# A change to a kernel

A Trainium2 kernel in raw Bass. Each change is traced through the code before it is run; then its result is given, and at the end why.

## The inputs

From the reference program:

~~~python
D_MODEL = 1024
BATCH = 1
SEQ = 256
DEPTH = 2
DEC_BATCH = 1
DEC_SEQ = 1024
PAST_LEN = 256
GRID_W = 64
HEAD_DIM = 64
A_HEADS = 8
A_KV_HEADS = 2
A_GROUP = A_HEADS // A_KV_HEADS
A_WIDTH = A_HEADS * HEAD_DIM
B_HEADS = 4
B_QK_DIM = 32
B_V_DIM = 64
B_WIDTH = B_HEADS * B_V_DIM
C_HEADS = 4
C_DK = 32
C_DV = 64
C_WIDTH = C_HEADS * C_DV
GATE_RANK = 16
GLA_TAU = 16.0
CHUNK = 64
D_MIX = A_WIDTH + B_WIDTH + C_WIDTH
Q_BLOCK = 128
ROPE_THETA = 10000.0
EPS = 1e-6
IN_SIZES = (A_WIDTH, A_KV_HEADS * HEAD_DIM, A_KV_HEADS * HEAD_DIM,
            B_HEADS * 2 * B_QK_DIM, B_HEADS * 2 * B_QK_DIM, B_WIDTH,
            C_HEADS * C_DK, C_HEADS * C_DK, C_WIDTH, 2 * GATE_RANK, D_MIX)
IN_WIDTH = sum(IN_SIZES)
kernel_name = 'hybrid_diffusion_parallel_heads_step'
~~~

The reference program's inputs, by name, type and shape:

~~~text
x_prompt: float32 [1, 256, 1024]
x_sample: float32 [1, 1024, 1024]
c: float32 [1, 1024]
cache_a_k: float32 [1, 2, 2, 256, 64]
cache_a_v: float32 [1, 2, 2, 256, 64]
cache_b_k: float32 [1, 2, 4, 256, 64]
cache_b_v: float32 [1, 2, 4, 256, 64]
state_c_fwd: float32 [1, 2, 4, 32, 64]
state_c_bwd: float32 [1, 2, 4, 32, 64]
c_ctx: float32 [1024]
w_mod: float32 [2, 1024, 3072]
b_mod: float32 [2, 3072]
g_pre: float32 [2, 1024]
g_post: float32 [2, 1024]
w_in: float32 [2, 1024, 3104]
w_out: float32 [2, 1024, 1024]
a_q_gain: float32 [2, 64]
a_k_gain: float32 [2, 64]
b_lambda_q1: float32 [2, 32]
b_lambda_k1: float32 [2, 32]
b_lambda_q2: float32 [2, 32]
b_lambda_k2: float32 [2, 32]
b_out_gain: float32 [2, 64]
c_gate_w_fwd: float32 [2, 16, 128]
c_gate_b_fwd: float32 [2, 128]
c_gate_w_bwd: float32 [2, 16, 128]
c_gate_b_bwd: float32 [2, 128]
c_out_gain: float32 [2, 64]
~~~

## The kernel

This version passes the check below. Parts that the changes do not touch are left out, as marked.

~~~python
from contextlib import ExitStack
import concourse.bass as bass
from concourse import mybir
F32 = mybir.dt.float32
F32R = mybir.dt.float32r
ACT = mybir.ActivationFunctionType
ALU = mybir.AluOpType
AX_X = mybir.AxisListType.X
P = 128
D_MODEL = 1024
DEPTH = 2
SEQ, DEC_SEQ, PAST = 256, 1024, 256
# ... lines 13 to 15 left out
B_HEADS, B_QK, B_V = 4, 32, 64
C_HEADS, C_DK, C_DV = 4, 32, 64
RANK, TAU = 16, 16.0
EPS = 1e-6
ROPE_THETA = 10000.0
KD = D_MODEL // P
TS = DEC_SEQ // P
TP = SEQ // P
T = TS + TP
TOK = T * P
NB = 512
# ... lines 27 to 34 left out
RING = 12
STAGES = 4
def tile_rows(t):
    return slice(t * P, (t + 1) * P)
# ... lines 39 to 45 left out
class ProjectionFront:
    def __init__(self, nc, ctx, l, io, per, s):
        self.l, self.io, self.per, self.s = l, io, per, s
        self.stage = ctx.enter_context(nc.sbuf_tensor("w_stage", [P, STAGES, NB], F32))
        self.xs = ctx.enter_context(nc.sbuf_tensor("x_tiles", [P, 2, D_MODEL], F32))
        self.xn = ctx.enter_context(nc.sbuf_tensor("x_normed", [P, D_MODEL], F32))
        self.ss = ctx.enter_context(nc.sbuf_tensor("x_stats", [P, 3, T], F32))
        self.tp = [ctx.enter_context(nc.psum_tensor(f"h_tr{i}", [P, KD, P], F32)) for i in range(2)]
# ... lines 54 to 63 left out
    def load_w(self, sp, first, end):
        s = self.s
        for n in range(first, min(end, KD * len(BLOCKS))):
# ... lines 67 to 72 left out
    def square(self, act, t):
        s, ss = self.s, self.ss
        act.wait_ge(s[f"p_x{t % 2}"], 16 * (t // 2 + 1))
        if t:
            act.wait_ge(s["p_turned"], t)
        act.activation(self.xn[:, :], self.xs[:, t % 2, :], ACT.Square, accum_out=ss[:, 0, t:t + 1]).then_inc(s["p_sq"], 1)
        act.wait_ge(s["p_sq"], t + 1)
        act.activation(ss[:, 1, t:t + 1], ss[:, 0, t:t + 1], ACT.Sqrt, bias=self.per["eps"][:, :],
                       scale=1.0 / D_MODEL).then_inc(s["p_std"], 1)
    def norm_x(self, dve, t):
        s, ss = self.s, self.ss
        dve.wait_ge(s["p_std"], t + 1)
        dve.reciprocal(ss[:, 2, t:t + 1], ss[:, 1, t:t + 1]).then_inc(s["p_rstd"], 1)
        dve.wait_ge(s["p_rstd"], t + 1)
        dve.tensor_scalar(self.xn[:, :], self.xs[:, t % 2, :], ss[:, 2, t:t + 1], None, ALU.mult).then_inc(s["p_xn"], 1)
    def turn(self, pe, t):
        s = self.s
        pe.wait_ge(s["p_xn"], t + 1)
        if t >= 2:
            pe.wait_ge(s["p_h32"], t - 1)
        for k in range(KD):
            mm = pe.transpose(self.tp[t % 2][:, k, :], self.xn[:, k * P:(k + 1) * P], self.per["ident"][:, :])
# ... lines 95 to 109 stand in the diff
        lams = sb("mod_lams", [P, 4, B_QK])
        prod = sb("mod_prod", [P, 2, B_QK])
        dots = sb("mod_dots", [P, 2])
        lam_c = sb("mod_lam_c", [P, 2])
        mod = sb("mod_cols", [P, 2, NT])
        one_scale = sb("mod_one_scale", [P, 2, KD])
# ... lines 116 to 122 stand in the diff
        @block.sync
        def _(sp):
            def load_w(i):
                c, k0 = i // 2, (i % 2) * KH
                if i >= WST:
                    sp.wait_ge(s["m_lo"], i - WST + 1)
                src = io["w_mod"][bass.ds(l, 1), k0 * P:(k0 + KH) * P, c * NB:(c + 1) * NB]
                sp.dma_start(wst[:, i % WST, :, :], src.rearrange("a (k p) n -> p (a k) n", p=P)).then_inc(s[f"m_w{i % WST}"], 16)
            for i in range(WST):
                load_w(i)
            sp.dma_start(rows[0:NT, :], layer(io["b_mod"]).rearrange("a (m p) -> (a m) p", p=P)).then_inc(s["m_small"], 16)
            sp.dma_start(rows[NT:NT + KD, :], layer(io["g_pre"]).rearrange("a (m p) -> (a m) p", p=P)).then_inc(s["m_small"], 16)
            sp.dma_start(rows[NT + KD:, :], layer(io["g_post"]).rearrange("a (m p) -> (a m) p", p=P)).then_inc(s["m_small"], 16)
            for i, name in enumerate(("b_lambda_q1", "b_lambda_k1", "b_lambda_q2", "b_lambda_k2")):
                sp.dma_start(lams[:, i, :], layer(io[name]).broadcast_to([P, B_QK])).then_inc(s["m_small"], 16)
            for i, name in enumerate(("a_q_gain", "a_k_gain", "b_out_gain", "c_out_gain")):
                sp.dma_start(per["gains"][:, i, :], layer(io[name]).broadcast_to([P, HEAD_DIM])).then_inc(s["m_small"], 16)
            sp.dma_start(lam_c[:, :], layer(io["lam_consts"]).broadcast_to([P, 2])).then_inc(s["m_small"], 16)
            C = C_HEADS * C_DK
            gw = per["gate_w"]
            sp.dma_start(gw[0:RANK, 0:C], layer(io["c_gate_w_fwd"]).rearrange("a r c -> (a r) c")).then_inc(s["m_small"], 16)
            sp.dma_start(gw[RANK:2 * RANK, C:2 * C], layer(io["c_gate_w_bwd"]).rearrange("a r c -> (a r) c")).then_inc(s["m_small"], 16)
            sp.dma_start(gw[2 * RANK:2 * RANK + 1, 0:C], layer(io["c_gate_b_fwd"])).then_inc(s["m_small"], 16)
            sp.dma_start(gw[2 * RANK:2 * RANK + 1, C:2 * C], layer(io["c_gate_b_bwd"])).then_inc(s["m_small"], 16)
            for i in range(WST, 2 * CH):
                load_w(i)
            f.load_x(sp, 0)
            f.load_x(sp, 1)
            f.load_w(sp, 0, STAGES)
        @block.tensor
        def _(pe):
# ... lines 154 to 160 stand in the diff
                c = i // 2
                pe.wait_ge(s["m_lo"], i + 1)
                if i % 2 == 0 and c >= 2:
# ... lines 164 to 198 stand in the diff
            do = Chain(dve, s["m_dve"])
# ... lines 200 to 228 stand in the diff
            return ctx.enter_context(nc.sbuf_tensor(name, shape, dt))
        h_hi = sb("h_hi", [P, KD, TOK], F32R)
        h_lo = sb("h_lo", [P, KD, TOK], F32R)
        w_hi = sb("w_hi", [P, RING, NB], F32R)
        w_lo = sb("w_lo", [P, RING, NB], F32R)
        stage, tp = f.stage, f.tp
        h32 = sb("h32", [P, KD, P])
        zt = sb("z_raw", [P, 3, NB])
# ... lines 237 to 239 left out
        zp = [ctx.enter_context(nc.psum_tensor(f"z_acc{i}", [P, NB], F32)) for i in range(4)]
        block = ctx.enter_context(nc.Block())
        Zs, Us = io["Zs"], io["Us"]
        NW = KD * len(BLOCKS)
        def group(t):
            return 0 if t < TS else 1
        uses = []
        for b, (kind, _, _) in enumerate(BLOCKS):
# ... lines 248 to 253 left out
        first_use = {b: min(i for i, u in enumerate(uses) if u[0] == b) for b in range(len(BLOCKS))}
        last_use = {b: max(i for i, u in enumerate(uses) if u[0] == b) for b in range(len(BLOCKS))}
        U_USE0 = first_use[len(BLOCKS) - 2]
        def new_stores(slot, i):
            return sum(2 for j in range(slot, i, 3) if j % T >= TS and BLOCKS[j // T][1] > 0)
        def tok_block(tb):
            return slice(tb * NB, min((tb + 1) * NB, TOK))
# ... lines 261 to 267 left out
        def _(sp):
            def store_z(b, t):
# ... lines 270 to 272 left out
                sp.dma_start(Zs[tile_rows(t), c0:c0 + NB], zo[:, i % 3, :]).then_inc(s[f"p_out{i % 3}"], 16)
                if t >= TS:
                    rows = slice((t - TS) * P, (t - TS + 1) * P)
# ... lines 276 to 281 left out
            def store_u(b, t):
# ... lines 283 to 286 left out
                sp.dma_start(Us[tile_rows(t), c0:c0 + NB], zo[:, i % 3, :]).then_inc(s[f"p_out{i % 3}"], 16)
# ... lines 288 to 307 left out
        def _(pe):
            def product(i, acc, lhs, rhs, b, w_first):
# ... lines 310 to 312 left out
                for k in range(KD):
# ... lines 314 to 317 left out
                    parts = ((h_hi, w_hi), (h_hi, w_lo), (h_lo, w_hi))
                    for q, (hh, ww) in enumerate(parts):
                        w_ap, h_ap = ww[:, slot, rhs if not w_first else lhs], hh[:, k, lhs if not w_first else rhs]
                        mm = pe.matmul(acc, w_ap if w_first else h_ap, h_ap if w_first else w_ap,
                                       start=(k == 0 and q == 0), stop=(k == KD - 1 and q == 2))
                        if last and q == 2 and k < KD - 1:
                            mm.then_inc(s["p_wfree"], 1)
                if last:
                    mm.then_inc(s["p_acc"], 1)
                else:
                    mm.then_inc(s["p_acc"], 1)
            f.turn(pe, 1)
            for i, (b, what, j) in enumerate(uses):
                acc = zp[i % 4]
# ... lines 332 to 344 left out
        def _(act):
            def hi_h(t):
                act.wait_ge(s["p_h32"], t + 1)
                act.copy(h_hi[:, :, tile_rows(t)], h32[:, :, :]).then_inc(s["p_hhi"], 1)
            def hi_w(n):
# ... lines 350 to 353 left out
                act.copy(w_hi[:, n % RING, 0:cols], stage[:, n % STAGES, 0:cols]).then_inc(s["p_whi"], 1)
            def evacuate(i):
                b, what, j = uses[i]
                act.wait_ge(s["p_acc"], i + 1)
                acc = zp[i % 4]
                if what == "z":
# ... lines 360 to 366 left out
                    act.copy(zt[:, i % 3, :], acc[:, :]).then_inc(s["p_ev"], 1)
                elif what == "u":
                    q = Z_BLOCKS * T + i - U_USE0
                    act.wait_ge(s[f"p_out{q % 3}"], 16 * len(range(q % 3, q, 3)))
                    act.activation(zo[:, q % 3, :], acc[:, :], ACT.Silu).then_inc(s["p_ev"], 1)
                elif what == "cv":
                    act.copy(per["cv"][:, j, :], acc[:, 0:2 * P]).then_inc(s["p_ev"], 1)
                else:
                    tb = tok_block(j)
                    rows = 2 * RANK if what == "lr" else P
                    dst = per["lrT"] if what == "lr" else per["cqT"] if what == "cT0" else per["ckT"]
                    act.copy(dst[0:rows, tb], acc[0:rows, 0:tb.stop - tb.start]).then_inc(s["p_ev"], 1)
# ... lines 379 to 409 left out
        def _(pool):
            for n in range(NW):
                cols = BLOCKS[n // KD][2]
                pool.wait_ge(s["p_whi"], n + 1)
                pool.tensor_tensor(w_lo[:, n % RING, 0:cols], stage[:, n % STAGES, 0:cols],
                                   w_hi[:, n % RING, 0:cols].bitcast(F32), ALU.subtract).then_inc(s["p_wlo"], 1)
        @block.vector
        def _(dve):
# ... lines 418 to 424 left out
                    ins = dve.tensor_scalar(h32[:, k, :], tp[t % 2][:, k, :], per["h_scale"][:, g, k:k + 1],
                                            per["h_shift"][:, g, k:k + 1], ALU.mult, ALU.add)
                ins.then_inc(s["p_h32"], 1)
            def lo_h(t):
                dve.wait_ge(s["p_hhi"], t + 1)
                dve.tensor_tensor(h_lo[:, :, tile_rows(t)], h32[:, :, :], h_hi[:, :, tile_rows(t)].bitcast(F32),
                                  ALU.subtract).then_inc(s["p_h"], 1)
# ... lines 432 to 447 left out
            def head_sums(i):
# ... lines 449 to 454 left out
                dve.tensor_reduce(hst[:, i % 2, 0, 0:heads], heads_view(tm[:, 0, 0:w], heads), AX_X,
                                  ALU.add).then_inc(s["p_hss"], 1)
# ... lines 457 to 508 left out
CHUNK = 64
NC_S, NC_P = DEC_SEQ // CHUNK, SEQ // CHUNK
S_SLOTS = NC_S + 1 + NC_P + 1
def gla_block(nc, l, io, per, mid, att, s):
    CD, CV = C_HEADS * C_DK, C_HEADS * C_DV
    with ExitStack() as ctx:
        def sb(name, shape, dt=F32):
            return ctx.enter_context(nc.sbuf_tensor(name, shape, dt))
        def ps(name):
            return ctx.enter_context(nc.psum_tensor(name, [P, NB], F32))
        oa2 = mid["oa"][:, :, :].rearrange("p t c -> p (t c)").rearrange("p (x t c) -> p x t c", x=2, t=T)
        ob2 = mid["ob"][:, :, :, :].rearrange("p a t c -> p (a t c)").rearrange("p (x t c) -> p x t c", x=2, t=T)
        gate, soft = oa2[:, 0, :, :], oa2[:, 1, :, :]
# ... lines 522 to 530 left out
        post = sb("post_by_row", [2 * KD, P])
# ... lines 532 to 537 left out
        def slot0(t):
            return 0 if t < TS else NC_S + 1
        def step_of(d, t, c):
            n = 2 * (t if t < TS else t - TS) + c
            chunks = NC_S if t < TS else NC_P
            return n if d == 0 else chunks - 1 - n
        backward = list(range(TS - 1, -1, -1)) + list(range(T - 1, TS - 1, -1))
        @block.sync
        def _(sp):
# ... lines 547 to 549 left out
            for d, name in enumerate(("state_c_fwd", "state_c_bwd")):
# ... lines 551 to 554 left out
            sp.dma_start(io["Gs"].rearrange("g (k p) -> (g k) p", p=P), post[:, :]).then_inc(s["g_stored"], 16)
# ... lines 556 to 559 left out
            for d, name in enumerate(("new_state_c_fwd", "new_state_c_bwd")):
# ... lines 561 to 565 left out
        def _(pe):
            pe.transpose(tr_ps[0:2 * KD, 0:P], per["post"][:, :, :].rearrange("p g k -> p (g k)"), per["ident"][:, :]).then_inc(s["g_postT"], 1)
            for i in range(T // 2):
                if i >= 2:
                    pe.wait_ge(s["g_min"], i - 1)
                for t in (2 * i, 2 * i + 1):
                    mm = pe.matmul(cum_ps[i % 2][:, (t % 2) * 2 * CD:(t % 2 + 1) * 2 * CD], per["lrT"][:, tile_rows(t)],
                                   per["gate_w"][:, :], start=True, stop=True)
# ... lines 574 to 579 stand in the diff
                    mm = pe.matmul(cum_ps[t % 2][:, d * P:(d + 1) * P], gate[:, t, d * CD:(d + 1) * CD], per["tri"][:, d, :],
                                   start=True, stop=True)
                mm.then_inc(s["g_cum"], 1)
            running_sums(0)
            running_sums(1)
            for t in range(T):
                b = t % 2
                pe.wait_ge(s["g_mul"], t + 1)
# ... lines 588 to 591 left out
                for d in range(2):
                    mm = pe.transpose(tr_ps[:, d * P:(d + 1) * P], kt[:, b, 1, d, :], per["ident"][:, :])
                mm.then_inc(s["g_tr"], 1)
# ... lines 595 to 606 left out
                for c in range(2):
                    rows = slice(c * CHUNK, (c + 1) * CHUNK)
                    for d in range(2):
                        mm = pe.matmul(ds_ps[c][:, d * CV:(d + 1) * CV], k2t[rows, b, d, :], per["cv"][rows, t, :],
                                       start=True, stop=True)
                mm.then_inc(s["g_ds"], 1)
# ... lines 613 to 615 left out
                for h in range(C_HEADS):
                    cols = slice(h * C_DV, (h + 1) * C_DV)
                    for d in range(2):
                        mm = pe.matmul(o_ps[:, cols], am[:, b, d, h, :], per["cv"][:, t, cols], start=(d == 0), stop=(d == 1))
                mm.then_inc(s["g_o"], 1)
            for n, t in enumerate(backward):
# ... lines 622 to 626 left out
                for c in range(2):
                    for d in range(2):
                        mm = pe.matmul(cum_ps[n % 2][c * CHUNK:(c + 1) * CHUNK, 0:CV], qt[:, t, d, c * CHUNK:(c + 1) * CHUNK],
                                       st[:, d, slot0(t) + step_of(d, t, c), :], start=(d == 0), stop=(d == 1))
                mm.then_inc(s["g_inter"], 1)
        @block.gpsimd
        def _(pool):
            def blockdiag(t):
# ... lines 635 to 638 left out
                for d in range(2):
                    ins = pool.tensor_tensor(qbd[:, b, d, :, :], qt[:, t, d, :].unsqueeze(1).broadcast_to([P, C_HEADS, P]),
                                             per["bdmask"][:, :].unsqueeze(2).broadcast_to([P, C_HEADS, P]), ALU.mult)
# ... lines 642 to 647 left out
        @block.scalar
        def _(act):
            do = Chain(act, s["g_act"])
            act.wait_ge(s["g_postT"], 1)
            act.copy(post[:, :], tr_ps[0:2 * KD, 0:P]).then_inc(s["g_post"], 1)
            for i in range(T // 2):
                act.wait_ge(s["g_pre"], i + 1)
                act.activation(soft[:, 2 * i:2 * i + 2, :], cum_ps[i % 2][:, :].rearrange("p (t c) -> p t c", t=2),
# ... lines 656 to 662 stand in the diff
                if t >= 2:
                    act.wait_ge(s["g_mul"], t - 1)
                cum = cum_ps[b][:, 0:2 * P].rearrange("p (d i) -> p d i", d=2)
                act.activation(ex[:, b, 0, :, :], cum, ACT.Exp, scale=1.0 / TAU)
                act.activation(ex[:, b, 1, :, :], cum, ACT.Exp, scale=-1.0 / TAU)
                do(act.mul(lc[:, b, 0, :], cum[:, 0, CHUNK - 1::CHUNK], 1.0 / TAU))
                do(act.mul(lc[:, b, 1, :], cum[:, 1, 0::CHUNK], 1.0 / TAU))
                act.activation(el[:, t, :, :], lc[:, b, :, :], ACT.Exp)
                for d in range(2):
                    for c in range(2):
                        cols = slice(c * CHUNK, (c + 1) * CHUNK)
                        ins = act.activation(ex[:, b, 2, d, cols], cum[:, d, cols], ACT.Exp, scale=-1.0 / TAU,
                                             bias=lc[:, b, d, c:c + 1])
                ins.then_inc(s["g_exp"], 1)
            exps(0)
            for t in range(T):
# ... lines 679 to 684 left out
                act.copy(k2t[:, b, :, :], tr_ps[:, 0:2 * P].rearrange("p (d f) -> p d f", d=2)).then_inc(s["g_k2t"], 1)
                act.wait_ge(s["g_o"], t + 1)
                act.copy(oi[:, t, :], o_ps[:, 0:CV]).then_inc(s["g_oi"], 1)
        @block.vector
        def _(dve):
# ... lines 690 to 692 left out
            for ap, value in ((kst["B"][:, :, ones0:ones1].bitcast(F32), 1.0), (kst["B"][:, :, ones1:].bitcast(F32), 0.0),
                              (qst["B"][:, :, ones0:].bitcast(F32), 0.0), (qst2[:, :, HEAD_DIM:].bitcast(F32), 0.0),
                              (v["A"][:, :, HEAD_DIM:], 1.0), (v["B"][:, :, HEAD_DIM:], 1.0)):
                dve.memset(ap, value).then_inc(s["a_ones"], 1)
            dve.memset(st[:, :, 0, :], 0.0).then_inc(s["g_zero"], 1)
            dve.memset(st[:, :, NC_S + 1, :], 0.0).then_inc(s["g_zero"], 1)
            for i in range(T // 2):
                dve.wait_ge(s["g_abs"], i + 1)
# ... lines 701 to 708 stand in the diff
                b = t % 2
                dve.wait_ge(s["g_exp"], t + 1)
                if t >= 2:
                    dve.wait_ge(s["g_at"], 2 * t - 2)
                q, k = both(per["cqT"][:, tile_rows(t)]), both(per["ckT"][:, tile_rows(t)])
                dve.scalar_tensor_tensor(out=qt[:, t, :, :], in0=q, scalar=float(C_DK) ** -0.5, in1=ex[:, b, 0, :, :],
                                         op0=ALU.mult, op1=ALU.mult).then_inc(s["g_qt"], 1)
                dve.tensor_tensor(kt[:, b, 0, :, :], k, ex[:, b, 1, :, :], ALU.mult)
                dve.tensor_tensor(kt[:, b, 1, :, :], k, ex[:, b, 2, :, :], ALU.mult).then_inc(s["g_mul"], 1)
            def advance(d, t, c):
                n = slot0(t) + step_of(d, t, c)
                do(dve.scalar_tensor_tensor(out=st[:, d, n + 1, :], in0=st[:, d, n, :], scalar=el[:, t, d, c:c + 1],
                                            in1=st[:, d, n + 1, :], op0=ALU.mult, op1=ALU.add))
            scale_qk(0)
            for t in range(T):
# ... lines 724 to 726 left out
                for d in range(2):
# ... lines 728 to 730 left out
                    dve.tensor_tensor(am[:, b, d, :, :], at_ps[d][:, :].rearrange("p (h i) -> p h i", h=C_HEADS),
                                      per["tri"][:, d, :].unsqueeze(1).broadcast_to([P, C_HEADS, P]),
                                      ALU.mult).then_inc(s["g_am"], 1)
                dve.wait_ge(s["g_ds"], t + 1)
                for c in range(2):
                    for d in range(2):
                        dst = st[:, d, slot0(t) + step_of(d, t, c) + 1, :].rearrange("p (h e) -> p h e", h=C_HEADS)
                        ins = dve.tensor_tensor(dst, ds_ps[c][:, d * CV:(d + 1) * CV].rearrange("p (h e) -> p h e", h=C_HEADS),
                                                per["bdmask"][:, :].unsqueeze(2).broadcast_to([P, C_HEADS, C_DV]), ALU.mult)
# ... lines 740 to 745 left out
            def join(n):
                t = backward[n]
                dve.wait_ge(s["g_inter"], n + 1)
                dve.tensor_tensor(oc[:, t, :], cum_ps[n % 2][:, 0:CV], oi[:, t, :], ALU.add).then_inc(s["g_oc"], 1)
# ... lines 750 to 761 left out
KEYS = KT * P
ATT_STEPS = KT_S + 1
PREP = 30
PREP_AT = (3, 3, 4, 4, 4, 3, 3, 3, 3, 0, 0)
PREP_Q, PREP_MAX, PREP_LAST = 3, 6, 27
HALF = 5
QK_W = {"A": HEAD_DIM, "B": B_QK}
SPLIT_CHAIN = {"A": 4, "B": 5}
def attention_front(nc, ctx):
    def sb(name, shape, dt=F32):
        return ctx.enter_context(nc.sbuf_tensor(name, shape, dt))
# ... lines 773 to 779 left out
def load_part(sp, s, l, io, u, dst, h, what, sem):
# ... lines 781 to 789 left out
    first = 0 if what == "q" else PAST // P
    sp.dma_start(dst[:, first:, 0:w], src).then_inc(s[sem], 16)
    if what != "q":
# ... lines 793 to 796 left out
        sp.dma_start(dst[:, 0:first, 0:w], src).then_inc(s[sem], 16)
# ... lines 798 to 802 left out
def split(pool, s, per, att, u, h, chain0):
    n = [0]
    def do(ins):
        n[0] += 1
        ins.then_inc(s["a_pool"], 1)
        pool.wait_ge(s["a_pool"], chain0 + n[0])
    def copy(dst, src):
        one = per["one"][:, :].unsqueeze(2).broadcast_to(list(src.shape))
        return pool.tensor_tensor(dst, src, one, ALU.mult)
# ... lines 812 to 826 left out
def attention_block(nc, l, io, per, mid, att, s):
    A, B = "A", "B"
# ... lines 829 to 831 left out
    with ExitStack() as ctx:
        def sb(name, shape, dt=F32):
            return ctx.enter_context(nc.sbuf_tensor(name, shape, dt))
        v, kst, qst, qst2 = att["v"], att["kst"], att["qst"], att["qst2"]
        kT = {u: sb(f"kT{u}", [P, KEYS], F32R) for u in (A, B)}
        kT2 = sb("kTA2", [P, KEYS], F32R)
        qT = {u: sb(f"qT{u}", [P, TOK], F32R) for u in (A, B)}
        qT2 = {u: sb(f"qT2{u}", [P, TOK], F32R) for u in (A, B)}
        pr = sb("probs", [P, 2, DEC_SEQ])
        nmx = sb("neg_max_parts", [P, T, 3])
# ... lines 842 to 845 left out
        sc = [ctx.enter_context(nc.psum_tensor(f"scores{i}", [P, 2, NB], F32)) for i in range(2)]
# ... lines 847 to 856 left out
        def _(sp):
            su, wst = output_front(per)
# ... lines 859 to 869 left out
        def _(pool):
            nA, nB = SPLIT_CHAIN[A], SPLIT_CHAIN[B]
            with pool.Fori(0, TURNS - 1) as h:
                pool.wait_ge(s["a_work"], PREP * (unit(A, h) + 1))
                split(pool, s, per, att, A, h + 1, (h + 1) * (nA + nB))
                pool.wait_ge(s["a_work"], PREP * (unit(B, h) + 1))
                split(pool, s, per, att, B, h + 1, (h + 1) * (nA + nB) + nA)
        @block.tensor
        def _(pe):
            def prep(u, h, i):
                p = unit(u, h)
                bank = wk[i % 2]
                first_unit = isinstance(h, int) and h == 0 and u == A
                if i < 2:
                    if not first_unit:
                        pe.wait_ge(s["a_wkdve"], (PREP - PREP_MAX) * p - 1 + i)
                elif i < PREP_MAX:
                    pe.wait_ge(s["a_wkact"], PREP_MAX * p + i - 1)
                elif i < PREP_MAX + 2:
                    pe.wait_ge(s["a_wkact"], PREP_MAX * p + PREP_MAX)
                else:
                    pe.wait_ge(s["a_wkdve"], (PREP - PREP_MAX) * p + i - 1 - PREP_MAX)
                if i == 0:
                    pe.wait_ge(s[f"a_split{u}"], h + 1)
                if i == PREP_LAST:
                    pe.wait_ge(s["a_nm"], p + 1)
                if i < PREP_Q:
                    for j in range(4):
                        mm = pe.matmul(bank[:, j * P:(j + 1) * P], kst[u][:, 4 * i + j, :], per["ident_r"][:, :],
                                       start=True, stop=True)
                elif i < PREP_MAX or i >= PREP_LAST:
                    g = i - (PREP_Q if i < PREP_MAX else PREP_LAST)
                    src = qst2 if u == A and i >= PREP_LAST else qst[u]
                    for t in range(4 * g, min(4 * g + 4, T)):
                        mm = pe.matmul(bank[:, (t - 4 * g) * P:(t - 4 * g + 1) * P], src[:, t, :], per["ident_r"][:, :],
                                       start=True, stop=True)
                else:
                    m, rows = i - PREP_MAX, P if u == A else 3 * B_QK
                    if m < 2 * TS:
                        parts = [(m // 2, (m % 2) * NB, NB)]
                    else:
                        q0 = 2 * (m - 2 * TS)
                        keys0 = 2 * NB if q0 < TS else KT_S * P
                        parts = [(q0, keys0, SEQ), (q0 + 1, keys0, SEQ)]
                    for x, (t, k0, n) in enumerate(parts):
                        mm = pe.matmul(bank[:, x * SEQ:x * SEQ + n], qT[u][0:rows, tile_rows(t)], kT[u][0:rows, k0:k0 + n],
                                       start=True, stop=True)
                mm.then_inc(s["a_work"], 1)
            def scores(u, h, j):
# ... lines 919 to 921 left out
                if j == 0:
                    pe.wait_ge(s["a_wkdve"], (PREP - PREP_MAX) * (unit(u, h) + 1))
                slot = sc[(j + (0 if u == A else ATT_STEPS)) % 2]
                for c in range(2):
# ... lines 926 to 929 left out
                    if u == A:
                        pe.matmul(out, kT[u][:, keys], qT[u][:, q], start=True, stop=False)
                        mm = pe.matmul(out, kT2[:, keys], qT2[u][:, q], start=False, stop=True)
                    else:
                        mm = pe.matmul(out, kT[u][:, keys], qT2[u][:, q], start=True, stop=True)
                mm.then_inc(s["a_scores"], 1)
            def weigh(u, h, j, part):
# ... lines 937 to 948 left out
                for t, probs, key in work:
                    o = ob[:, t // HALF, (t % HALF) * (HEAD_DIM + 1):(t % HALF + 1) * (HEAD_DIM + 1)]
                    mm = pe.matmul(o, probs, v[u][:, key, :], start=(j == 0 and t % HALF == 0),
                                   stop=(j == KT_S - 1 or (j == KT_S and key == KT - 1)), skip_group_check=True)
                if part == 1:
                    mm.then_inc(s["a_pv"], 1)
            def run_unit(u, h, nxt):
                def prep_uses(first, n):
                    for i in range(first, first + n):
                        prep(*nxt, i)
# ... lines 959 to 964 left out
                for j in range(ATT_STEPS):
# ... lines 966 to 972 left out
                    elif done < PREP_LAST:
                        prep_uses(done, (n + 1) // 2)
                        weigh(u, h, j, 0)
                        prep_uses(done + (n + 1) // 2, n // 2)
                        weigh(u, h, j, 1)
                        scores_ahead(j)
                    else:
                        weigh(u, h, j, 0)
                        prep_uses(done, (n + 1) // 2)
                        weigh(u, h, j, 1)
# ... lines 983 to 989 stand in the diff
            with pe.Fori(0, TURNS - 1) as h:
                run_unit(A, h, (B, h))
                run_unit(B, h, (A, h + 1))
            run_unit(A, TURNS - 1, (B, TURNS - 1))
            run_unit(B, TURNS - 1, None)
        @block.scalar
        def _(act):
            def stand(u, h, i):
                p = unit(u, h)
                act.wait_ge(s["a_work"], PREP * p + i + 1)
                bank = wk[i % 2]
                if i < PREP_Q:
                    cols = slice(i * NB, (i + 1) * NB)
                    ins = act.copy(kT[u][:, cols], bank[:, :])
                    if u == A:
                        ins = act.copy(kT2[0:HEAD_DIM, cols], bank[0:HEAD_DIM, :])
                else:
                    cols = slice((i - PREP_Q) * NB, min((i - PREP_Q + 1) * NB, TOK))
                    ins = act.copy(qT[u][:, cols], bank[:, 0:cols.stop - cols.start])
                ins.then_inc(s["a_wkact"], 1)
            def exps(u, h, j):
# ... lines 1011 to 1015 left out
                if j < KT_S:
                    act.activation(pr[:, b, :], sc[b][:, :, :].rearrange("p c n -> p (c n)"), ACT.Exp,
                                   scale=SCALE[u]).then_inc(s["a_exp"], 1)
                else:
                    act.activation(pr[:, b, :].rearrange("p (c n) -> p c n", c=2)[:, :, 0:SEQ], sc[b][:, :, 0:SEQ], ACT.Exp,
                                   scale=SCALE[u]).then_inc(s["a_exp"], 1)
            def run_unit(u, h, nxt):
                for j in range(ATT_STEPS):
# ... lines 1024 to 1027 left out
                    if not nxt and j == ATT_STEPS // 2:
                        act.wait_ge(s["g_css"], 1)
                        act.activation(stats[:, 1, :, :], stats[:, 0, :, :], ACT.Sqrt, bias=per["eps"][:, :],
                                       scale=1.0 / C_DV).then_inc(s["g_cstd"], 1)
            for i in range(PREP_MAX):
                stand(A, 0, i)
            with act.Fori(0, TURNS - 1) as h:
                run_unit(A, h, (B, h))
                run_unit(B, h, (A, h + 1))
            run_unit(A, TURNS - 1, (B, TURNS - 1))
            run_unit(B, TURNS - 1, None)
        @block.vector
        def _(dve):
            def own(u, h, n):
# ... lines 1042 to 1048 stand in the diff
                        dst, src = nmx[:, m // 2, m % 2:m % 2 + 1], wk[i % 2][:, :]
                    else:
                        q0 = 2 * (m - 2 * TS)
                        dst = nmx[:, q0:q0 + 2, 2] if q0 < TS else nm[:, TS:T]
                        src = wk[i % 2][:, :].rearrange("p (t n) -> p t n", t=2)
                    dve.tensor_reduce(dst, src, AX_X, ALU.max, negate=True).then_inc(s["a_wkdve"], 1)
                dve.wait_ge(s["a_wkdve"], (PREP - PREP_MAX) * p + PREP_LAST - PREP_MAX)
                dve.tensor_reduce(nm[:, 0:TS], nmx[:, 0:TS, :], AX_X, ALU.min).then_inc(s["a_own"], 1)
# ... lines 1057 to 1060 left out
                dve.tensor_tensor(mc[:, :, 1], nm[:, :], mc[:, :, 0].bitcast(F32), ALU.subtract).then_inc(s["a_nm"], 1)
                for i in range(PREP_LAST, PREP):
                    cols = slice((i - PREP_LAST) * NB, min((i - PREP_LAST + 1) * NB, TOK))
                    dve.wait_ge(s["a_work"], PREP * p + i + 1)
                    dve.tensor_copy(qT2[u][:, cols], wk[i % 2][:, 0:cols.stop - cols.start]).then_inc(s["a_wkdve"], 1)
            def output(u, h):
# ... lines 1067 to 1075 left out
                r = rs[:, :, :].unsqueeze(3).broadcast_to([P, 2, HALF, HEAD_DIM])
                dve.tensor_tensor(dst, o[:, :, :, 0:HEAD_DIM], r, ALU.mult).then_inc(s["a_out"], 1)
            def gla_norm():
                do = Chain(dve, s["g_norm"])
                oc = mid["oc"]
                do(dve.tensor_tensor(csq[:, :, :], oc[:, :, :], oc[:, :, :], ALU.mult))
                dve.tensor_reduce(stats[:, 0, :, :], csq[:, :, :].rearrange("p t (h e) -> p t h e", h=C_HEADS), AX_X,
                                  ALU.add).then_inc(s["g_css"], 1)
# ... lines 1084 to 1088 left out
                do(dve.tensor_tensor(o4, o4, per["gains"][:, 3, :].unsqueeze(1).broadcast_to([P, T * C_HEADS, C_DV]), ALU.mult))
# ... lines 1090 to 1105 left out
def load_su(sp, s, io, su, t):
    sp.dma_start(su[:, t % 2, :], io["Us"][tile_rows(t), :]).then_inc(s[f"o_su{t % 2}"], 16)
# ... lines 1108 to 1110 left out
def output_block(nc, l, io, per, mid, s):
    BV = B_HEADS * B_V
    AW = A_HEADS * HEAD_DIM
    with ExitStack() as ctx:
        def sb(name, shape, dt=F32):
            return ctx.enter_context(nc.sbuf_tensor(name, shape, dt))
        w_hi = sb("wo_hi", [P, KD, D_MODEL], F32R)
        w_lo = sb("wo_lo", [P, KD, D_MODEL], F32R)
        gp = sb("post_rows", [P, 2, D_MODEL])
        su, wst = output_front(per)
# ... lines 1121 to 1128 left out
        m_hi = sb("mT_hi", [P, 2, KD, P], F32R)
        m_lo = sb("mT_lo", [P, 2, KD, P], F32R)
        tp = [ctx.enter_context(nc.psum_tensor(f"m_tr{i}", [P, KD, P], F32)) for i in range(2)]
        yp = [ctx.enter_context(nc.psum_tensor(f"y_acc{i}", [P, D_MODEL], F32)) for i in range(2)]
# ... lines 1133 to 1136 left out
        def _(sp):
# ... lines 1138 to 1161 left out
            for g in range(2):
                sp.dma_start(gp[:, g, :], io["Gs"][g:g + 1, :].broadcast_to([P, D_MODEL])).then_inc(s["o_gp"], 16)
# ... lines 1164 to 1170 left out
        def _(pe):
            def turn(t):
# ... lines 1173 to 1175 left out
                for k in range(KD):
                    mm = pe.transpose(tp[t % 2][:, k, :], mx[:, k * P:(k + 1) * P], per["ident"][:, :])
                mm.then_inc(s["o_turned"], 1)
            turn(0)
            turn(1)
            for t in range(T):
# ... lines 1182 to 1184 left out
                for c in range(2):
                    cols = slice(c * NB, (c + 1) * NB)
                    for k in range(KD):
                        if t == 0:
                            pe.wait_ge(s["o_wlo"], k + 1)
                        for q, (mm_, ww) in enumerate(((m_hi, w_hi), (m_hi, w_lo), (m_lo, w_hi))):
                            mm = pe.matmul(yp[t % 2][:, cols], mm_[:, t % 2, k, :], ww[:, k, cols],
                                           start=(k == 0 and q == 0), stop=(k == KD - 1 and q == 2))
                mm.then_inc(s["o_acc"], 1)
# ... lines 1194 to 1196 left out
        def _(act):
# ... lines 1198 to 1201 left out
            def hi(t):
                act.wait_ge(s["o_turned"], t + 1)
                if t >= 2:
                    act.wait_ge(s["o_acc"], t - 1)
                act.copy(m_hi[:, t % 2, :, :], tp[t % 2][:, :, :]).then_inc(s["o_mhi"], 1)
            def w_split(k):
                act.wait_ge(s[f"o_w{k % 4}"], 16 * (k // 4 + 1))
                act.copy(w_hi[:, k, :], wst[k % 4][:, 0:D_MODEL]).then_inc(s["o_whi"], 1)
# ... lines 1210 to 1235 left out
        def _(pool):
            for k in range(KD):
                pool.wait_ge(s["o_whi"], k + 1)
                pool.tensor_tensor(w_lo[:, k, :], wst[k % 4][:, 0:D_MODEL], w_hi[:, k, :].bitcast(F32),
                                   ALU.subtract).then_inc(s["o_wlo"], 1)
        @block.vector
        def _(dve):
            do = Chain(dve, s["o_dve"])
            def b_diff(t):
# ... lines 1245 to 1247 left out
                do(dve.scalar_tensor_tensor(out=bo[:, t % 2, :, :], in0=o[:, 1::2, t, :], scalar=per["neg_lam"][:, 0:1],
                                            in1=o[:, 0::2, t, :], op0=ALU.mult, op1=ALU.add))
                do(dve.tensor_tensor(bsq[:, :, :], bo[:, t % 2, :, :], bo[:, t % 2, :, :], ALU.mult))
                dve.tensor_reduce(bst[:, t % 2, 0, :], bsq[:, :, :], AX_X, ALU.add).then_inc(s["o_bss"], 1)
            def mix(t):
# ... lines 1253 to 1263 left out
                dve.tensor_tensor(mx[:, AW + BV:], mid["oc"][:, t, :], su[:, b, AW + BV:], ALU.mult).then_inc(s["o_mix"], 1)
            def lo(t):
                dve.wait_ge(s["o_mhi"], t + 1)
                dve.tensor_tensor(m_lo[:, t % 2, :, :], tp[t % 2][:, :, :], m_hi[:, t % 2, :, :].bitcast(F32),
                                  ALU.subtract).then_inc(s["o_mlo"], 1)
            def finish(t):
# ... lines 1270 to 1273 left out
                dve.scalar_tensor_tensor(out=yt[:, b, :], in0=yp[b][:, :], scalar=yst[:, 2, t:t + 1], in1=gp[:, g, :],
                                         op0=ALU.mult, op1=ALU.mult).then_inc(s["o_y1"], 1)
                dve.wait_ge(s["o_y1"], t + 1)
                dve.wait_ge(s[f"o_x{b}"], 16 * (t // 2 + 1))
                dve.tensor_tensor(yt[:, b, :], yt[:, b, :], xt[:, b, :], ALU.add).then_inc(s["o_y"], 1)
# ... lines 1279 to 1293 left out
def prologue_block(nc, io, per, s):
    with ExitStack() as ctx:
        crow = ctx.enter_context(nc.sbuf_tensor("cond_rows", [2 * KD, P], F32))
        tr = ctx.enter_context(nc.psum_tensor("cond_tr", [P, NB], F32))
# ... lines 1298 to 1310 left out
        def _(dve):
# ... lines 1312 to 1314 left out
            dve.memset(per["one"][:, :], 1.0).then_inc(s["c_set"], 1)
            dve.wait_ge(s["c_load"], 16 * len(loads))
            dve.tensor_copy(per["ident_r"][:, :], per["ident"][:, :]).then_inc(s["c_set"], 1)
            dve.wait_ge(s["c_set"], 5)
        @block.tensor
        def _(pe):
            pe.wait_ge(s["c_load"], 16 * len(loads))
            pe.transpose(tr[:, 0:2 * KD], crow[:, :], per["ident"][0:2 * KD, 0:2 * KD]).then_inc(s["c_tr"], 1)
# ... lines 1323 to 1339 left out
def program(nc, io):
    with ExitStack() as ctx:
        def sb(name, shape, dt=F32):
            return ctx.enter_context(nc.sbuf_tensor(name, shape, dt))
        s = {n: ctx.enter_context(nc.semaphore(n)) for n in SEMS}
        per = {
            "ident": sb("ident", [P, P]), "ident_r": sb("ident_r", [P, P], F32R), "tri": sb("tri", [P, 2, P]), "bdmask": sb("bdmask", [P, C_HEADS]),
            "cosA": sb("cosA", [P, TS, HEAD_DIM]), "sinA": sb("sinA", [P, TS, HEAD_DIM]),
            "cosB": sb("cosB", [P, TS, B_QK]), "sinB": sb("sinB", [P, TS, B_QK]),
            "cond": sb("cond", [P, KD, 2]), "eps": sb("eps", [P, 1]), "one": sb("one", [P, 1]),
            "gains": sb("gains", [P, 4, HEAD_DIM]), "neg_lam": sb("neg_lam", [P, 1]),
            "h_scale": sb("h_scale", [P, 2, KD]), "h_shift": sb("h_shift", [P, 2, KD]), "post": sb("post", [P, 2, KD]),
# ... lines 1352 to 1416 left out
~~~

## The check

Each version is built for the chip and then run in the instruction-level simulator with its race detector on. The run must end, and the outputs must be finite and agree with the reference within bounds. A version can fail by a data race, a semaphore race, a deadlock, NaN or inf, wrong values, a read of memory that it has not written, or a refusal by the build. The simulator fills memory that was never written with NaN and refuses most reads of bytes that still belong to an earlier tile.

## Change 1, to the kernel above

~~~diff
--- before.py
+++ after.py
@@ -95,15 +95,15 @@
         mm.then_inc(s["p_turned"], 1)
 def modulation_block(nc, l, io, per, f, s):
     NT = 3 * KD
-    WST, KH = 4, KD // 2
+    WST, WSP, KH = 4, 3, KD // 2
     CH = 3 * D_MODEL // NB
     MB = NB // P
     with ExitStack() as ctx:
         def sb(name, shape, dt=F32):
             return ctx.enter_context(nc.sbuf_tensor(name, shape, dt))
         wst = sb("mod_w", [P, WST, KH, NB])
-        w_hi = sb("mod_w_hi", [P, 2, KH, NB], F32R)
-        w_lo = sb("mod_w_lo", [P, 2, KH, NB], F32R)
+        w_hi = sb("mod_w_hi", [P, WSP, KH, NB], F32R)
+        w_lo = sb("mod_w_lo", [P, WSP, KH, NB], F32R)
         cond = sb("mod_cond", [P, KD, P], F32R)
         parts = sb("mod_parts", [2 * 2, CH, NB])
         rows = sb("mod_rows", [NT + 2 * KD, P])
@@ -116,7 +116,10 @@
         bcols = sb("mod_bcols", [P, NT + 2 * KD])
         acc = [ctx.enter_context(nc.psum_tensor(f"mod_acc{i}", [P, NB], F32)) for i in range(2)]
         tr = ctx.enter_context(nc.psum_tensor("mod_tr", [P, NB], F32))
-        col = ctx.enter_context(nc.psum_tensor("mod_col", [P, NT, 4], F32))
+        col = ctx.enter_context(nc.psum_tensor("mod_col", [P, 2 * KD, 4], F32))
+        gate_col = tr[:, 2 * NT:2 * NT + 4 * KD].rearrange("p (m s) -> p m s", s=4)
+        def sums(m0, m1):
+            return col[:, m0:m1, :] if m1 <= 2 * KD else gate_col[:, m0 - 2 * KD:m1 - 2 * KD, :]
         block = ctx.enter_context(nc.Block())
         def layer(ap):
             return ap[bass.ds(l, 1)]
@@ -154,7 +157,7 @@
             def turn(c):
                 pe.wait_ge(s["m_evac"], c + 1)
                 for m in range(MB):
-                    mm = pe.transpose(col[:, c * MB + m, :], parts[:, c, m * P:(m + 1) * P], per["ident"][0:4, 0:4])
+                    mm = pe.transpose(sums(c * MB + m, c * MB + m + 1).rearrange("p m s -> p (m s)"), parts[:, c, m * P:(m + 1) * P], per["ident"][0:4, 0:4])
                 mm.then_inc(s["m_turned"], 1)
             pe.wait_ge(s["m_cond"], 2)
             for i in range(2 * CH):
@@ -164,35 +167,40 @@
                     pe.wait_ge(s["m_evac"], c - 1)
                 for kk in range(KH):
                     for q, w in enumerate((w_hi, w_lo)):
-                        mm = pe.matmul(acc[c % 2][:, :], cond[:, (i % 2) * KH + kk, :], w[:, i % 2, kk, :],
+                        mm = pe.matmul(acc[c % 2][:, :], cond[:, (i % 2) * KH + kk, :], w[:, i % WSP, kk, :],
                                        start=(i % 2 == 0 and kk == 0 and q == 0), stop=(i % 2 == 1 and kk == KH - 1 and q == 1))
                 mm.then_inc(s["m_used"], 1)
                 if i % 2 and c:
                     turn(c - 1)
+                if i == WST:
+                    pe.wait_ge(s["m_small"], 16 * 16)
+                    pe.transpose(tr[:, 0:NT + 2 * KD], rows[:, :], per["ident"][0:NT + 2 * KD, 0:NT + 2 * KD]).then_inc(s["m_tr"], 1)
             f.turn(pe, 0)
-            pe.wait_ge(s["m_small"], 16 * 16)
-            pe.transpose(tr[:, 0:NT + 2 * KD], rows[:, :], per["ident"][0:NT + 2 * KD, 0:NT + 2 * KD]).then_inc(s["m_tr"], 1)
             turn(CH - 1)
         @block.scalar
         def _(act):
             def hi(i):
                 act.wait_ge(s[f"m_w{i % WST}"], 16 * (i // WST + 1))
-                if i >= 2:
-                    act.wait_ge(s["m_used"], i - 1)
-                act.copy(w_hi[:, i % 2, :, :], wst[:, i % WST, :, :]).then_inc(s["m_hi"], 1)
-            hi(0)
-            hi(1)
+                if i >= WSP:
+                    act.wait_ge(s["m_used"], i - WSP + 1)
+                act.copy(w_hi[:, i % WSP, :, :], wst[:, i % WST, :, :]).then_inc(s["m_hi"], 1)
+            for i in range(WSP):
+                hi(i)
             for c in range(CH):
-                if c + 1 < CH:
-                    hi(2 * c + 2)
+                if c + 2 < CH:
+                    hi(2 * c + 3)
+                    act.wait_ge(s["m_used"], 2 * c + 2)
+                    act.copy(parts[:, c, :], acc[c % 2][0:4, :]).then_inc(s["m_evac"], 1)
+                    hi(2 * c + 4)
+                    if c == 1:
+                        act.wait_ge(s["m_dot"], 2)
+                        act.activation(dots[:, :], dots[:, :], ACT.Exp).then_inc(s["m_exp"], 1)
                 else:
-                    f.square(act, 0)
-                act.wait_ge(s["m_used"], 2 * c + 2)
-                act.copy(parts[:, c, :], acc[c % 2][0:4, :]).then_inc(s["m_evac"], 1)
-                if c + 1 < CH:
-                    hi(2 * c + 3)
-            act.wait_ge(s["m_dot"], 2)
-            act.activation(dots[:, :], dots[:, :], ACT.Exp).then_inc(s["m_exp"], 1)
+                    if c + 1 < CH:
+                        hi(2 * c + 3)
+                        f.square(act, 0)
+                    act.wait_ge(s["m_used"], 2 * c + 2)
+                    act.copy(parts[:, c, :], acc[c % 2][0:4, :]).then_inc(s["m_evac"], 1)
             f.square(act, 1)
         @block.vector
         def _(dve):
@@ -200,29 +208,38 @@
             do(dve.memset(cond[:, :, :].bitcast(F32), 0.0))
             do(dve.tensor_copy(cond[:, :, 0:2], per["cond"][:, :, :]))
             dve.tensor_tensor(cond[:, :, 2:4], per["cond"][:, :, :], cond[:, :, 0:2].bitcast(F32), ALU.subtract).then_inc(s["m_cond"], 2)
+            def both(ap, n):
+                return ap.unsqueeze(1).broadcast_to([P, 2, n])
+            def columns(m0, m1):
+                out = mod[:, :, m0:m1]
+                for g0 in (0, 2):
+                    add = both(bcols[:, m0:m1], m1 - m0) if g0 == 0 else out
+                    do(dve.tensor_tensor(out, sums(m0, m1)[:, :, g0:g0 + 2].rearrange("p m g -> p g m"), add, ALU.add))
             for i in range(2 * CH):
                 dve.wait_ge(s["m_hi"], i + 1)
-                dve.tensor_tensor(w_lo[:, i % 2, :, :], wst[:, i % WST, :, :], w_hi[:, i % 2, :, :].bitcast(F32),
+                dve.tensor_tensor(w_lo[:, i % WSP, :, :], wst[:, i % WST, :, :], w_hi[:, i % WSP, :, :].bitcast(F32),
                                   ALU.subtract).then_inc(s["m_lo"], 1)
+                if i == WST:
+                    dve.wait_ge(s["m_small"], 16 * 16)
+                    do(dve.tensor_tensor(prod[:, :, :], lams[:, 0:4:2, :], lams[:, 1:4:2, :], ALU.mult))
+                    dve.tensor_reduce(dots[:, :], prod[:, :, :], AX_X, ALU.add).then_inc(s["m_dot"], 2)
+                if i == 2 * WST:
+                    dve.wait_ge(s["m_exp"], 1)
+                    do(dve.tensor_tensor(per["neg_lam"][:, :], dots[:, 1:2], dots[:, 0:1], ALU.subtract))
+                    do(dve.tensor_tensor(per["neg_lam"][:, :], per["neg_lam"][:, :], lam_c[:, 0:1], ALU.subtract))
+                    do(dve.tensor_scalar(per["gains"][:, 2, :], per["gains"][:, 2, :], lam_c[:, 1:2], None, ALU.mult))
+                    dve.wait_ge(s["m_tr"], 1)
+                    do(dve.tensor_copy(bcols[:, :], tr[:, 0:NT + 2 * KD]))
             f.norm_x(dve, 0)
-            dve.wait_ge(s["m_small"], 16 * 16)
-            do(dve.tensor_tensor(prod[:, :, :], lams[:, 0:4:2, :], lams[:, 1:4:2, :], ALU.mult))
-            dve.tensor_reduce(dots[:, :], prod[:, :, :], AX_X, ALU.add).then_inc(s["m_dot"], 2)
-            dve.wait_ge(s["m_exp"], 1)
-            do(dve.tensor_tensor(per["neg_lam"][:, :], dots[:, 1:2], dots[:, 0:1], ALU.subtract))
-            do(dve.tensor_tensor(per["neg_lam"][:, :], per["neg_lam"][:, :], lam_c[:, 0:1], ALU.subtract))
-            do(dve.tensor_scalar(per["gains"][:, 2, :], per["gains"][:, 2, :], lam_c[:, 1:2], None, ALU.mult))
-            dve.wait_ge(s["m_tr"], 1)
-            do(dve.tensor_copy(bcols[:, :], tr[:, 0:NT + 2 * KD]))
+            dve.wait_ge(s["m_turned"], 2 * KD // MB)
+            columns(0, 2 * KD)
+            do(dve.tensor_copy(per["h_shift"][:, :, :], mod[:, :, 0:KD]))
+            do(dve.tensor_scalar(one_scale[:, :, :], mod[:, :, KD:2 * KD], 1.0, None, ALU.add))
+            do(dve.tensor_tensor(per["h_scale"][:, :, :], one_scale[:, :, :], both(bcols[:, NT:NT + KD], KD), ALU.mult))
+            f.norm_x(dve, 1)
             dve.wait_ge(s["m_turned"], CH)
-            for g in range(2):
-                do(dve.tensor_tensor(mod[:, g, :], col[:, :, g], bcols[:, 0:NT], ALU.add))
-                do(dve.tensor_tensor(mod[:, g, :], mod[:, g, :], col[:, :, 2 + g], ALU.add))
-                do(dve.tensor_copy(per["h_shift"][:, g, :], mod[:, g, 0:KD]))
-                do(dve.tensor_scalar(one_scale[:, g, :], mod[:, g, KD:2 * KD], 1.0, None, ALU.add))
-                do(dve.tensor_tensor(per["h_scale"][:, g, :], one_scale[:, g, :], bcols[:, NT:NT + KD], ALU.mult))
-                do(dve.tensor_tensor(per["post"][:, g, :], mod[:, g, 2 * KD:], bcols[:, NT + KD:], ALU.mult))
-            f.norm_x(dve, 1)
+            columns(2 * KD, NT)
+            do(dve.tensor_tensor(per["post"][:, :, :], mod[:, :, 2 * KD:], both(bcols[:, NT + KD:], KD), ALU.mult))
 def projection_block(nc, l, io, per, f, s):
     with ExitStack() as ctx:
         def sb(name, shape, dt=F32):
@@ -574,6 +591,8 @@
                 mm.then_inc(s["g_pre"], 1)
             pe.wait_ge(s["g_gate"], 1)
             def running_sums(t):
+                if t == 2:
+                    pe.wait_ge(s["g_gate"], 2)
                 if t >= 2:
                     pe.wait_ge(s["g_exp"], t - 1)
                 for d in range(2):
@@ -656,7 +675,8 @@
                                ACT.Abs).then_inc(s["g_abs"], 1)
             act.wait_ge(s["g_abs"], T // 2)
             do(act.activation(soft[:, :, :], soft[:, :, :], ACT.Exp, scale=-1.0))
-            act.activation(soft[:, :, :], soft[:, :, :], ACT.Ln, bias=per["one"][:, :]).then_inc(s["g_ln"], 1)
+            for part in (slice(0, 2), slice(2, T)):
+                act.activation(soft[:, part, :], soft[:, part, :], ACT.Ln, bias=per["one"][:, :]).then_inc(s["g_ln"], 1)
             def exps(t):
                 b = t % 2
                 act.wait_ge(s["g_cum"], t + 1)
@@ -701,8 +721,9 @@
                 dve.tensor_scalar(gate[:, 2 * i:2 * i + 2, :], cum_ps[i % 2][:, :].rearrange("p (t c) -> p t c", t=2),
                                   0.0, None, ALU.min).then_inc(s["g_min"], 1)
             dve.wait_ge(s["g_min"], T // 2)
-            dve.wait_ge(s["g_ln"], 1)
-            dve.tensor_tensor(gate[:, :, :], gate[:, :, :], soft[:, :, :], ALU.subtract).then_inc(s["g_gate"], 1)
+            for i, part in enumerate((slice(0, 2), slice(2, T))):
+                dve.wait_ge(s["g_ln"], i + 1)
+                dve.tensor_tensor(gate[:, part, :], gate[:, part, :], soft[:, part, :], ALU.subtract).then_inc(s["g_gate"], 1)
             def both(ap):
                 return ap.unsqueeze(1).broadcast_to([P, 2, P])
             def scale_qk(t):
@@ -983,7 +1004,17 @@
                         prep_uses(done + (n + 1) // 2, n // 2)
                         scores_ahead(j)
                     done += n
-            for i in range(PREP):
+            for i in range(PREP_MAX):
+                prep(A, 0, i)
+            pe.wait_ge(s["a_wkact"], PREP_MAX)
+            for t in range(TS):
+                if t >= 2:
+                    pe.wait_ge(s["a_wkdve"], 2 * (t - 1))
+                for c in range(2):
+                    mm = pe.matmul(sc[t % 2][:, c, :], qT[A][:, tile_rows(t)], kT[A][:, c * NB:(c + 1) * NB],
+                                   start=True, stop=True)
+                mm.then_inc(s["a_work"], 2)
+            for i in range(PREP_MAX + 2 * TS, PREP):
                 prep(A, 0, i)
             scores(A, 0, 0)
             scores(A, 0, 1)
@@ -1042,7 +1073,11 @@
                 return 2 * unit(u, h) + n
             def maxima(u, h):
                 p = unit(u, h)
-                for i in range(PREP_MAX, PREP_LAST):
+                first = isinstance(h, int) and h == 0 and u == A
+                for t in range(TS if first else 0):
+                    dve.wait_ge(s["a_work"], PREP_MAX + 2 * (t + 1))
+                    dve.tensor_reduce(nmx[:, t, 0:2], sc[t % 2][:, :, :], AX_X, ALU.max, negate=True).then_inc(s["a_wkdve"], 2)
+                for i in range(PREP_MAX + (2 * TS if first else 0), PREP_LAST):
                     m = i - PREP_MAX
                     dve.wait_ge(s["a_work"], PREP * p + i + 1)
                     if m < 2 * TS:
~~~

### Trace

1. The hunks in order.
 - `modulation_block` constants: `WSP = 3`; `w_hi`, `w_lo` grow from 2 to 3 slots of [KH, NB].
 - PSUM: `col` shrinks from [P, 24, 4] to [P, 16, 4]; `gate_col` is a view of `tr` at columns 48..80.
 - PE: `turn` writes through `sums`; matmuls read slot `i % 3`; the rows transpose moves to after i == 4.
 - ACT: `hi` uses 3 slots and runs further ahead; the `dots` Exp moves to c == 1; `square(0)` moves to c == 4.
 - DVE: small work moves into the i loop at i == 4 and i == 8; `columns` in two parts; `norm_x(1)` earlier.
 - GLA: `g_ln` and `g_gate` split in two increments.
 - Attention: the first unit's score maxima go through `sc` rather than `wk`, stepping `a_work` and `a_wkdve` by 2.

2. Constants: KD = 8, NT = 24, CH = 6, MB = 4, KH = 4, 2*CH = 12. SBUF growth is 2 tensors × 4 × 512 × 4 = 16 KiB per partition. The block holds wst 32 KiB, w_hi and w_lo 24 KiB each, cond 4 KiB, parts 12 KiB, about 97 KiB; f adds stage 8, xs 8, xn 4 KiB. The persistent tensors' list is partly left out, so no total can be formed; the projection block's h_hi and h_lo alone need 80 KiB and its rings 48 KiB, w_lo included (12 × 2 KiB each), so it is larger than this block.

3. PSUM. `tr` is [P, 512]; columns 0:40 take the rows transpose (NT + 2KD = 40), gate_col is 48:80. Do they overlap? 2*NT = 48 ≥ 40, and 48 + 32 = 80. No overlap. They share a bank, however. PE writes gate_col in turn(4) and turn(5), since m = 16..23. DVE reads `tr[:, 0:40]` at i == 8. If PE writes gate_col at that moment, the Trainium skill's PSUM page calls that a bank collision. turn(4) needs m_evac ≥ 5, and is issued at i = 11, after `m_lo` ≥ 12. DVE issues m_lo 9 at i == 8 before the copy; m_lo 10..12 come after `do(tensor_copy)`, where Chain waits on completion (its body is left out, its use elsewhere is a chained wait). So m_lo 12 implies the copy finished. Ordered.

4. `col` bank: turns 0..3 fill 0..16. DVE `columns(0, 16)` waits `m_turned` ≥ 2*8//4 = 4. turn(4), turn(5) then touch only `tr`, so DVE reading `col` is in another bank. Is the read of col's last write complete? m_turned 4 comes from turn(3)'s last transpose, and matmuls complete in order. Then columns(16, 24) waits m_turned 6. No PE use of `tr` follows. f.turn(0) uses f.tp, separate banks. PSUM banks: tp 2 × [8,128] fp32 = 4 KiB each = 4 banks, acc 2, tr 1, col 1: 8, as before.

5. `sums(m, m+1)` in turn: m1 ≤ 16 picks col, else gate_col[m-16]; `"p m s -> p (m s)"` gives [P, 4]. Transpose of parts [4, 128] to [128, 4]: same shape as before. An fp32 transpose write with bank bits: nothing accumulates here. The rows transpose at i == 4 into `tr` comes while acc accumulates in another bank; no effect.

6. PE at i == 4 waits m_small 256. The loads: 3 + 4 + 4 + 1 + 4 = 16 DMAs on sp, issued before `load_w(4)`, and after loads 0..3. No wait of sp precedes them, so no cycle. For i ≥ 4 load_w waits m_lo i-3. `rows` complete at 256: total is exactly 256, so only full arrival meets it.

7. ACT order: hi(0), hi(1), hi(2); c=0: hi(3), wait used 2, evac 0, hi(4); c=1: hi(5), used 4, evac, hi(6), then Exp; c=2: hi(7), evac, hi(8); c=3: hi(9), evac, hi(10); c=4: hi(11), square(0), used 10, evac; c=5: evac. hi(i) is 0..11 once each. hi(3) waits used 1: PE product 0 needs m_lo 1, which needs m_hi 1. hi(4) waits used 2. hi(5) waits used 3, product 2 (c=1) needs m_lo 3 and m_hi 3, fine; product 4 (c=2) waits m_evac 1, given. hi(7) waits used 5.
 Does Exp at c=1 deadlock? It waits m_dot 2, produced by DVE at i == 4 after m_hi 5 (done) and m_small. Fine. DVE at i == 8 waits m_exp (ACT issues before hi(7)) and m_tr (PE after product 4: needs m_lo 5, m_evac 1, m_small). Fine. DVE i=8 needs m_hi 9, at c=2, after used 6; product 5 needs m_lo 6. turn(1) after i=5 is turn(c-1) with c=2, m_evac 2: ACT c=1 evac, which waits used 4; fine. square(0) waits x load: sp loads x after load_w(11), which needs m_lo 8. No cycle.

8. Slots: w_lo slot i%3 rewritten by DVE at i; guarded? m_hi i+1 follows ACT's wait on used i-2, i.e. product i-3 done. hi(3) overwrites w_hi slot 0 also read by DVE's lo(0): product 0 waited m_lo 1. Good. wst slot reuse still waits m_lo.
 Exp on dots: m_dot 2 is by the reduce; `do` before it orders prod. `dots` read after m_exp.

9. DVE `columns`: out [P, 2, n]; sums[...] rearranged p g m; PSUM one input, SBUF the other: legal. bcols broadcast. Second trip adds out, in place, chained. h_scale, h_shift are [P,2,8], matching. h_shift and h_scale use only mod 0..16. post waits 6. norm_x(1) is moved before `m_turned` 6: it waits p_std 2, from square(1), which waits p_turned 1 from f.turn(0) on PE before turn(5). f.turn(0) waits p_xn 1 from norm_x(0), earlier on DVE. No cycle. xn is read by turn(0) and overwritten by square(1) after p_turned 1. `norm_x` ends unchained, as before in last place; now followed by columns that touch other memory. Chain's count on m_dve is not disturbed because norm_x uses p_ semaphores.

10. GLA split. T = 10; parts 0:2 and 2:10. The second Ln and first subtract touch disjoint tiles. Semaphore g_ln: 1 then 2, from one queue. PE running_sums(0), (1) need g_gate 1 and read gate 0, 1; t == 2 waits 2. cum_ps[0], [1] banks: g_gate 1 follows g_min 5, so DVE's reads of cum_ps are over, and ACT's Abs reads ended by g_abs 5. Is g_ln reset across layers, or counted absolutely elsewhere? The waits are per-layer constants as g_min; the reset code is left out and did serve the earlier counts. ACT `exps(0)` comes after both Lns. A missing chain between ACT's Exp and Ln is covered by `do`.

11. Attention: PE issues prep(A,0,0..5), a_work 6. Then waits a_wkact 6, that is kT and qT complete. For t 0..7: two matmuls into sc[t%2], two banks of 512 (c=0,1), a_work += 2 on the last. Only one increment instruction of 2; DVE waits 6 + 2(t+1) = 8, 10, ..., 22. a_wkdve 2 each: PE at t waits 2(t-1): t = 2 waits 2, reduce 0 done. Good. After: a_work 22 = 6 + 16; a_wkdve 16. prep i=22: waits a_wkdve 22-1-6 = 15 (p = 0), met at 16 exactly. i = 23 waits 16. DVE i = 22 waits a_work 23. Matches.
 A wait of 15 with increments of 2 is unambiguous here: the eighth increment must land.
 Full K rows: qT[A], kT[A] at all 128 partitions versus rows = P for A: same. `keys` 0..1024 as before.
 wk bank reuse: i = 22 writes wk[0], last used by prep 4, evacuated under a_wkact 6; i = 23 wk[1], prep 5. Good.
 Is sc free for `scores(A,0,0)` afterwards? It waits a_wkdve 24, after all maxima. And does PE reach prep PREP_LAST with a_nm from DVE: fine.
 Before: sc[0] in the first unit is untouched. ACT's `exps` waits a_scores, unaffected. PREP_MAX + 2*TS = 22 < 27. DVE `first` uses `isinstance(h, int)`: the first call is maxima(A, 0) by the printed test `prep(A, 0, i)`; DVE's call lines are left out. If it were inside a loop register, first would be false, yet PE's own test `first_unit` uses the same form.

12. Reduce operand: `nmx[:, t, 0:2]` out [P, 2], in sc [P, 2, 512] spanning two banks, AX_X innermost, negate. The old form read one bank per reduce; a PSUM read over two banks already appears in `pr` exps. PE in t+1 writes the other sc. Values equal. DVE reads nmx chained by the `a_wkdve` wait of 21, which is met only past the later steps: 16 + 5 = 21. Good.

13. The remaining risk is semaphore steps: `m_dot` incremented by 2 as before, `then_inc(…, 2)` appears in m_cond too. A step of 2 on a_work beside steps of 1 on the same engine stays ordered. The riskiest new access is the PE write to gate_col in the bank that DVE copies bcols from, closed by `pe.wait_ge(s["m_lo"], i + 1)` at i = 11. No fault appears; the forecast is that the version passes.

Verdict before the run: it passes the check (chance of passing: 80 in 100).

### Result

The version passed the check.

## Why change 1 passed

A near version failed with a data race:

~~~text
PsumBankConflict: PSUM bank conflict (core 0): PE WRITE(mod_col) and the earlier DVE READ(mod_col) both use PSUM bank 7, partitions 0-31, and nothing orders them: the earlier instruction is DVE instruction #29 and engine PE is only synchronized with DVE instructions through #26.
Prior Instruction I-524 : DVE TensorTensor wait:S[m_turned]>=4 out=[dt.float32@mod_cols_set:[[48, 128], [24, 2], [1, 16]]] in=[dt.float32@mod_col_set:[[96, 128], [1, 2], [4, 16]], dt.float32@mod_bcols_set:[[40, 128], [0, 2], [1, 16]]] op=AluOpType.add  update:S[m_dve]++1
[cut]
~~~

From that version to this one:

~~~diff
--- before.py
+++ after.py
@@ -117,5 +117,8 @@
         acc = [ctx.enter_context(nc.psum_tensor(f"mod_acc{i}", [P, NB], F32)) for i in range(2)]
         tr = ctx.enter_context(nc.psum_tensor("mod_tr", [P, NB], F32))
-        col = ctx.enter_context(nc.psum_tensor("mod_col", [P, NT, 4], F32))
+        col = ctx.enter_context(nc.psum_tensor("mod_col", [P, 2 * KD, 4], F32))
+        gate_col = tr[:, 2 * NT:2 * NT + 4 * KD].rearrange("p (m s) -> p m s", s=4)
+        def sums(m0, m1):
+            return col[:, m0:m1, :] if m1 <= 2 * KD else gate_col[:, m0 - 2 * KD:m1 - 2 * KD, :]
         block = ctx.enter_context(nc.Block())
         def layer(ap):
@@ -155,5 +158,5 @@
                 pe.wait_ge(s["m_evac"], c + 1)
                 for m in range(MB):
-                    mm = pe.transpose(col[:, c * MB + m, :], parts[:, c, m * P:(m + 1) * P], per["ident"][0:4, 0:4])
+                    mm = pe.transpose(sums(c * MB + m, c * MB + m + 1).rearrange("p m s -> p (m s)"), parts[:, c, m * P:(m + 1) * P], per["ident"][0:4, 0:4])
                 mm.then_inc(s["m_turned"], 1)
             pe.wait_ge(s["m_cond"], 2)
@@ -212,5 +215,5 @@
                 for g0 in (0, 2):
                     add = both(bcols[:, m0:m1], m1 - m0) if g0 == 0 else out
-                    do(dve.tensor_tensor(out, col[:, m0:m1, g0:g0 + 2].rearrange("p m g -> p g m"), add, ALU.add))
+                    do(dve.tensor_tensor(out, sums(m0, m1)[:, :, g0:g0 + 2].rearrange("p m g -> p g m"), add, ALU.add))
             for i in range(2 * CH):
                 dve.wait_ge(s["m_hi"], i + 1)
~~~

The change makes DVE read the modulation sums in two parts. The first, `columns(0, 2 * KD)`, starts after `dve.wait_ge(s["m_turned"], 2 * KD // MB)`, that is 4 of 6, while PE still has turns 4 and 5 to write. In the near version those turns wrote the same tensor `mod_col`. The message names that pair: a PE write and DVE instruction #29, waiting `m_turned` ≥ 4, both in bank 7, partitions 0-31, with PE synchronized with DVE only through #26. The columns differ, but the bank is shared. The PSUM page of the Trainium skill states the same rule: two engines on one bank and quadrant collide even at disjoint columns.

The passing version shrinks `col` to `[P, 2 * KD, 4]` and sends m = 16 to 23 to `gate_col`, columns 48 to 79 of `tr`. PE's late turns then leave DVE's bank alone. `tr` has its own earlier DVE reader, `do(dve.tensor_copy(bcols[:, :], tr[:, 0:NT + 2 * KD]))`, at i == 8. Turn 4 comes after product 11, behind `pe.wait_ge(s["m_lo"], i + 1)` = 12, and DVE issues its subtractions 9 to 11 only after that chained copy. The last part, `columns(2 * KD, NT)`, waits for `m_turned` ≥ 6.

The trace in hindsight. Steps 3 and 4 decided it: step 4 keeps `col` free of late PE writes and step 3 orders the `tr` copy before turn 4. Step 13 names the `tr` access as riskiest; the near run shows the hazard that the split into `gate_col` removes, which step 4 covers.

Step 3 says "m_lo 10..12 come after `do(tensor_copy)`", which is right. 

Steps 3, 9 and 10 rest on `Chain`, step 7 on `load_x`, step 10 on semaphore resets and step 11 on DVE's call of `maxima`, all left out. The pass settles these doubts for the simulator only; the chip was not run.

To carry over. When a PSUM reader is moved ahead of the last writes to its tensor, check which bank the remaining TensorE writes use, not whether the columns overlap, and recheck the earlier readers of any bank that takes those writes over.
